# Vector engine: scheduling of the weight-tile splits around the second layer's mixer output heads

A Trainium2 kernel in raw Bass, reviewed for correctness before it was run.

## The reference

~~~python
import math
import jax
import jax.numpy as jnp
from jax import lax
import numpy as np
D_MODEL = 1024
BATCH = 1
SEQ = 256
DEPTH = 2
HEAD_DIM = 64
N_HEADS_GDN = 6
N_HEADS_DSW = 6
N_HEADS_SB = 4
D_GDN = N_HEADS_GDN * HEAD_DIM
D_DSW = N_HEADS_DSW * HEAD_DIM
D_SB = N_HEADS_SB * HEAD_DIM
D_MIX = D_GDN + D_DSW + D_SB
CONV_WIDTH = 4
GDN_CHUNK = 64
DSW_CONFIGS = ((128, 1), (512, 4), (2048, 16))
SB_BLOCK = 128
D_FF = 2816
N_EXPERTS = 8
TOP_K = 2
MOE_D_FF = 3584
PLE_DIM = 256
N_DENSE = (DEPTH + 1) // 2
N_MOE = DEPTH // 2
RMS_EPS = 1e-6
IN_SPLITS = (D_GDN,) * 4 + (N_HEADS_GDN,) * 2 + (D_DSW,) * 3 + (D_SB,) * 3
D_IN = 4 * D_GDN + 2 * N_HEADS_GDN + 3 * D_DSW + 3 * D_SB
kernel_name = 'hybrid_gdn_dilated_stickbreaking_moe'
F32 = jnp.float32
def rms_norm(x, w):
    xf = x.astype(F32)
    y = xf * lax.rsqrt(jnp.mean(xf * xf, axis=-1, keepdims=True) + RMS_EPS)
    return (y * w.astype(F32)).astype(x.dtype)
def l2_normalize(x):
    xf = x.astype(F32)
    return xf * lax.rsqrt(jnp.sum(xf * xf, axis=-1, keepdims=True) + RMS_EPS)
def to_heads(t, n_heads):
    b, s, _ = t.shape
    return t.reshape(b, s, n_heads, -1).transpose(0, 2, 1, 3)
def from_heads(t):
    b, h, s, d = t.shape
    return t.transpose(0, 2, 1, 3).reshape(b, s, h * d)
def causal_depthwise_conv(x, w):
    c = x.shape[-1]
    y = lax.conv_general_dilated(
        x, w.astype(x.dtype)[:, None, :], window_strides=(1,),
        padding=[(CONV_WIDTH - 1, 0)], dimension_numbers=('NWC', 'WIO', 'NWC'),
        feature_group_count=c)
    return jax.nn.silu(y)
def gated_delta_rule(q, k, v, g, beta):
    b, h, s, dk = q.shape
    dv = v.shape[-1]
    c = GDN_CHUNK
    n = s // c
    def chunks(t):
        t = t.astype(F32).reshape(b, h, n, c, *t.shape[3:])
        return jnp.moveaxis(t, 2, 0)
    q = chunks(q) * (dk ** -0.5)
    k, v, g, beta = chunks(k), chunks(v), chunks(g), chunks(beta)
    G = jnp.cumsum(g, axis=-1)
    idx = jnp.arange(c)
    causal = idx[:, None] >= idx[None, :]
    strict = idx[:, None] > idx[None, :]
    decay = jnp.exp(jnp.where(causal, G[..., :, None] - G[..., None, :], -jnp.inf))
    kk = jnp.einsum('nbhid,nbhjd->nbhij', k, k)
    tri = jnp.where(strict, beta[..., :, None] * kk * decay, 0.0) + jnp.eye(c, dtype=F32)
    rhs = jnp.concatenate([v * beta[..., None], k * (beta * jnp.exp(G))[..., None]], axis=-1)
    sol = lax.linalg.triangular_solve(tri, rhs, left_side=True, lower=True, unit_diagonal=True)
    u, w = sol[..., :dv], sol[..., dv:]
    qk = jnp.einsum('nbhid,nbhjd->nbhij', q, k) * decay
    q_dec = q * jnp.exp(G)[..., None]
    k_dec = k * jnp.exp(G[..., -1:] - G)[..., None]
    g_tot = jnp.exp(G[..., -1])[..., None, None]
    def step(state, xs):
        u_n, w_n, qk_n, q_n, k_n, gt_n = xs
        v_new = u_n - jnp.einsum('bhcd,bhde->bhce', w_n, state)
        o_n = jnp.einsum('bhcd,bhde->bhce', q_n, state) + jnp.einsum('bhij,bhje->bhie', qk_n, v_new)
        state = state * gt_n + jnp.einsum('bhcd,bhce->bhde', k_n, v_new)
        return state, o_n
    s0 = jnp.zeros((b, h, dk, dv), F32)
    _, o = lax.scan(step, s0, (u, w, qk, q_dec, k_dec, g_tot))
    return jnp.moveaxis(o, 0, 2).reshape(b, h, s, dv)
def gdn_mixer(q, k, v, z, a, bl, conv_w, a_log, dt_bias, norm_w):
    qkv = causal_depthwise_conv(jnp.concatenate([q, k, v], axis=-1), conv_w)
    q, k, v = jnp.split(qkv, 3, axis=-1)
    q = l2_normalize(to_heads(q, N_HEADS_GDN))
    k = l2_normalize(to_heads(k, N_HEADS_GDN))
    v = to_heads(v, N_HEADS_GDN)
    g = -jnp.exp(a_log.astype(F32)) * jax.nn.softplus(a.astype(F32) + dt_bias.astype(F32))
    beta = jax.nn.sigmoid(bl.astype(F32))
    o = gated_delta_rule(q, k, v, g.transpose(0, 2, 1), beta.transpose(0, 2, 1))
    o = from_heads(rms_norm(o, norm_w))
    return (o * jax.nn.silu(z.astype(F32))).astype(z.dtype)
def alibi_slopes(n):
    return 2.0 ** (-8.0 * (jnp.arange(n, dtype=F32) + 1.0) / n)
def dilated_window_attention(q, k, v, slopes, window, dilation):
    b, h, s, d = q.shape
    r = dilation
    span = window // dilation
    blk = span
    L = s // r
    nb = -(-L // blk)
    lp = nb * blk
    def sub(t):
        t = t.reshape(b, h, L, r, d).transpose(0, 1, 3, 2, 4)
        t = jnp.pad(t, ((0, 0), (0, 0), (0, 0), (0, lp - L), (0, 0)))
        return t.reshape(b, h, r, nb, blk, d)
    def with_prev(t):
        prev = jnp.pad(t[:, :, :, :-1], ((0, 0), (0, 0), (0, 0), (1, 0), (0, 0), (0, 0)))
        return jnp.concatenate([prev, t], axis=4)
    qb = sub(q)
    kc, vc = with_prev(sub(k)), with_prev(sub(v))
    scores = jnp.einsum('bhrnqd,bhrnkd->bhrnqk', qb, kc).astype(F32) * (d ** -0.5)
    qi = jnp.arange(blk)[:, None]
    ki = jnp.arange(2 * blk)[None, :]
    dist = qi - ki + blk
    n_idx = jnp.arange(nb)[:, None, None]
    valid = (dist >= 0) & (dist <= span) & (n_idx * blk + ki - blk >= 0)
    bias = -slopes[:, None, None, None, None] * (dist * r).astype(F32)
    scores = jnp.where(valid, scores + bias, -jnp.inf)
    m = jnp.max(scores, axis=-1, keepdims=True)
    e = jnp.exp(scores - m)
    den = jnp.sum(e, axis=-1, keepdims=True)
    o = jnp.einsum('bhrnqk,bhrnkd->bhrnqd', e, vc.astype(F32)) / den
    lse = (m + jnp.log(den))[..., 0]
    def unsub(t):
        t = t.reshape(b, h, r, lp, *t.shape[5:])[:, :, :, :L]
        t = jnp.moveaxis(t, 2, 3)
        return t.reshape(b, h, s, *t.shape[4:])
    return unsub(o), unsub(lse)
def dsw_mixer(q, k, v):
    slopes = alibi_slopes(N_HEADS_DSW)
    outs = []
    lses = []
    for window, dilation in DSW_CONFIGS:
        o_c, lse_c = dilated_window_attention(q, k, v, slopes, window, dilation)
        outs.append(o_c)
        lses.append(lse_c)
    wts = jax.nn.softmax(jnp.stack(lses, axis=0), axis=0)
    return jnp.sum(wts[..., None] * jnp.stack(outs, axis=0), axis=0)
def stick_breaking_attention(q, k, v):
    b, h, s, d = q.shape
    nb = s // SB_BLOCK
    kf = k.astype(F32)
    vf = v.astype(F32)
    qb = jnp.moveaxis(q.astype(F32).reshape(b, h, nb, SB_BLOCK, d), 2, 0) * (d ** -0.5)
    key_pos = jnp.arange(s)
    def block(args):
        q_blk, start = args
        z = jnp.einsum('bhqd,bhkd->bhqk', q_blk, kf)
        t = start + jnp.arange(SB_BLOCK)
        before = key_pos[None, :] < t[:, None]
        log_keep = jnp.where(before, jax.nn.log_sigmoid(-z), 0.0)
        suffix = lax.cumsum(log_keep, axis=3, reverse=True) - log_keep
        a = jnp.where(before, jnp.exp(jax.nn.log_sigmoid(z) + suffix), 0.0)
        return jnp.einsum('bhqk,bhkd->bhqd', a, vf)
    o = lax.map(block, (qb, jnp.arange(nb) * SB_BLOCK))
    return jnp.moveaxis(o, 0, 2).reshape(b, h, s, d)
def token_mixers(hn, w_in, conv_w, a_log, dt_bias, gdn_norm_w, dsw_norm_w, sb_norm_w, w_out):
    proj = hn @ w_in
    cuts = [int(c) for c in np.cumsum(IN_SPLITS)[:-1]]
    (gq, gk, gv, gz, ga, gb, dq, dk, dv, sq, sk, sv) = jnp.split(proj, cuts, axis=-1)
    o_gdn = gdn_mixer(gq, gk, gv, gz, ga, gb, conv_w, a_log, dt_bias, gdn_norm_w)
    o_dsw = dsw_mixer(to_heads(dq, N_HEADS_DSW), to_heads(dk, N_HEADS_DSW), to_heads(dv, N_HEADS_DSW))
    o_dsw = from_heads(rms_norm(o_dsw, dsw_norm_w))
    o_sb = stick_breaking_attention(to_heads(sq, N_HEADS_SB), to_heads(sk, N_HEADS_SB), to_heads(sv, N_HEADS_SB))
    o_sb = from_heads(rms_norm(o_sb, sb_norm_w))
    o = jnp.concatenate([o_gdn.astype(hn.dtype), o_dsw.astype(hn.dtype), o_sb.astype(hn.dtype)], axis=-1)
    return o @ w_out
def swiglu(x, w1, w3, w2):
    return (jax.nn.silu(x @ w1) * (x @ w3)) @ w2
def moe_swiglu(x, router_w, w1, w3, w2):
    logits = (x @ router_w).astype(F32)
    top_val, top_idx = lax.top_k(logits, TOP_K)
    top_w = jax.nn.softmax(top_val, axis=-1)
    gates = jnp.sum(jax.nn.one_hot(top_idx, N_EXPERTS, dtype=F32) * top_w[..., None], axis=-2)
    y = jnp.zeros(x.shape, F32)
    for e in range(N_EXPERTS):
        y = y + gates[..., e:e + 1] * swiglu(x, w1[e], w3[e], w2[e]).astype(F32)
    return y.astype(x.dtype)
def setup_inputs(seed: int = 0) -> dict:
    key = jax.random.key(seed)
    ks = jax.random.split(key, 24)
    def nrm(k, shape, scale):
        return scale * jax.random.normal(k, shape, F32)
    dt = jnp.exp(jax.random.uniform(ks[6], (DEPTH, N_HEADS_GDN), F32, math.log(1e-3), math.log(1e-1)))
    return {
        'x': nrm(ks[0], (BATCH, SEQ, D_MODEL), 1.0),
        'p': nrm(ks[1], (DEPTH, BATCH, SEQ, PLE_DIM), 1.0),
        'attn_norm_w': 1.0 + nrm(ks[2], (DEPTH, D_MODEL), 0.02),
        'w_in': nrm(ks[3], (DEPTH, D_MODEL, D_IN), D_MODEL ** -0.5),
        'conv_w': nrm(ks[4], (DEPTH, CONV_WIDTH, 3 * D_GDN), CONV_WIDTH ** -0.5),
        'a_log': jnp.log(jax.random.uniform(ks[5], (DEPTH, N_HEADS_GDN), F32, 1.0, 16.0)),
        'dt_bias': dt + jnp.log(-jnp.expm1(-dt)),
        'gdn_norm_w': 1.0 + nrm(ks[7], (DEPTH, HEAD_DIM), 0.02),
        'dsw_norm_w': 1.0 + nrm(ks[8], (DEPTH, HEAD_DIM), 0.02),
        'sb_norm_w': 1.0 + nrm(ks[9], (DEPTH, HEAD_DIM), 0.02),
        'w_out': nrm(ks[10], (DEPTH, D_MIX, D_MODEL), D_MIX ** -0.5),
        'ffn_norm_w': 1.0 + nrm(ks[11], (DEPTH, D_MODEL), 0.02),
        'ffn_w1': nrm(ks[12], (N_DENSE, D_MODEL, D_FF), D_MODEL ** -0.5),
        'ffn_w3': nrm(ks[13], (N_DENSE, D_MODEL, D_FF), D_MODEL ** -0.5),
        'ffn_w2': nrm(ks[14], (N_DENSE, D_FF, D_MODEL), D_FF ** -0.5),
        'router_w': nrm(ks[15], (N_MOE, D_MODEL, N_EXPERTS), D_MODEL ** -0.5),
        'moe_w1': nrm(ks[16], (N_MOE, N_EXPERTS, D_MODEL, MOE_D_FF), D_MODEL ** -0.5),
        'moe_w3': nrm(ks[17], (N_MOE, N_EXPERTS, D_MODEL, MOE_D_FF), D_MODEL ** -0.5),
        'moe_w2': nrm(ks[18], (N_MOE, N_EXPERTS, MOE_D_FF, D_MODEL), MOE_D_FF ** -0.5),
        'ple_proj': nrm(ks[19], (DEPTH, PLE_DIM, D_MODEL), PLE_DIM ** -0.5),
        'ple_norm_w': 1.0 + nrm(ks[20], (DEPTH, D_MODEL), 0.02),
        'ple_gate': nrm(ks[21], (DEPTH, D_MODEL, D_MODEL), D_MODEL ** -0.5),
        'final_norm_w': 1.0 + nrm(ks[22], (D_MODEL,), 0.02),
    }
def reference(x, p, attn_norm_w, w_in, conv_w, a_log, dt_bias, gdn_norm_w, dsw_norm_w,
              sb_norm_w, w_out, ffn_norm_w, ffn_w1, ffn_w3, ffn_w2, router_w, moe_w1,
              moe_w3, moe_w2, ple_proj, ple_norm_w, ple_gate, final_norm_w):
    h = x
    for i in range(DEPTH):
        hn = rms_norm(h, attn_norm_w[i])
        h = h + token_mixers(hn, w_in[i], conv_w[i], a_log[i], dt_bias[i], gdn_norm_w[i],
                             dsw_norm_w[i], sb_norm_w[i], w_out[i])
        hn = rms_norm(h, ffn_norm_w[i])
        j = i // 2
        if i % 2 == 0:
            h = h + swiglu(hn, ffn_w1[j], ffn_w3[j], ffn_w2[j])
        else:
            h = h + moe_swiglu(hn, router_w[j], moe_w1[j], moe_w3[j], moe_w2[j])
        gate = jax.nn.sigmoid(rms_norm(h, ple_norm_w[i]) @ ple_gate[i])
        h = h + (p[i] @ ple_proj[i]) * gate
    return rms_norm(h, final_norm_w)
_drawn_inputs = setup_inputs
def setup_inputs(seed=0):
    import zlib
    import numpy as np
    out = dict(_drawn_inputs(seed))
    spreads = {}
    factors = {'gdn_norm_w': 18.714,
     'dsw_norm_w': 8.245,
     'sb_norm_w': 9.881,
     'ple_norm_w': 200.0,
     'final_norm_w': 22.621,
     'ffn_norm_w': 4.719}
    for name, (base, spread) in spreads.items():
        noise = np.random.default_rng([zlib.crc32(name.encode()), seed]).standard_normal(out[name].shape)
        drawn = base * np.exp(spread * noise) if base else spread * noise
        out[name] = jnp.asarray(drawn.astype(out[name].dtype))
    for name, factor in factors.items():
        out[name] = (out[name] * factor).astype(out[name].dtype)
    return out
~~~

## The kernel before

This version passed the check below.

Parts that the change does not touch are left out, as marked.

~~~python
from contextlib import ExitStack
import numpy as np
import concourse.bass as bass
from concourse import mybir
ALU = mybir.AluOpType
ACT = mybir.ActivationFunctionType
F32 = mybir.dt.float32
F32R = mybir.dt.float32r
I32 = mybir.dt.int32
AX_X = mybir.AxisListType.X
P = 128
T, D = 256, 1024
NB = T // P
KC = D // P
DEPTH = 2
HD = 64
HG, HW, HS = 6, 6, 4
DG, DW, DS = HG * HD, HW * HD, HS * HD
CONV = 4
FF = 2816
NF = FF // P
NE, TOPK, MFF = 8, 2, 3584
NJ = MFF // 512
PLE = 256
EPS = 1e-6
SCALE = HD ** -0.5
SLOPES = [2.0 ** (-8.0 * (i + 1.0) / HW) for i in range(HW)]
WINDOWS = ((128, 1), (512, 4), (2048, 16))
FAR = -1e30
MORE = T * TOPK // (P + 1)
NI = NE + MORE + 1
FIRST = 4
RING = 6
LEAD = 4
SLOT = 2048
GS, GW = 4, 384
HEAD_PARTS = ((DG, HW, 0), (0, HG, NB * HW), (DG + DW, HS, NB * (HW + HG)))
OUT_CHUNKS = (3, 4, 5, 0, 1, 2, 6, 7)
OUT_TILES = ((0, 2, 1), (2, 1, 1), (3, 2, 3), (5, 1, 3), (6, 2, 2))
NLEV = 7
SMALL = 4
SIDE = 1 << SMALL
NBLK = P // SIDE
NSYS = NB * HG
NPAIR = NSYS * NBLK
CQ = 9
CA = 10
# ... lines 48 to 80 left out
EARLY, LATE = (0, 1), (2, 3)
ASIDE = (("exp", (-1, -1, -1, 0, 0, 0)), ("E", (0, 0, 1, 2, 2, 3)), ("F", (1, 1, 2, 3, 3, 3)), ("log1p", (3,)),
         ("squares", (3,)), ("gate", (6,)), ("softplus", (7, 7, 7, 7)), ("scales", (8,)), ("CS", (11, 11, 11, 11)),
         ("splits", (7, 10)))
WHO_ASIDE = {"E": "v", "F": "v", "CS": "v"}
# ... lines 86 to 152 left out
def ple_tiles(t):
    L = 0
# ... lines 155 to 232 left out
def plan_loads(tiles):
# ... lines 234 to 264 left out
    def group(ph, j, kinds="AB"):
        for kind in kinds:
            ahead = ("LG",) if (kind, ph) == ("A", "first") else None
            add((kind, ph, j, 0), (kind, ph, j), signal=True, behind=ahead)
            add((kind, ph, j, 1), (kind, ph, j), behind=ahead)
    def rest_of_item(ph):
        for j in range(1, NJ):
# ... lines 272 to 306 left out
CONSTS = {}
# ... lines 308 to 313 left out
NCONST = _at
def shape_constants():
# ... lines 316 to 325 left out
    put("slots", np.tile(i, (P, 1)))
# ... lines 327 to 338 left out
    put("lower8", np.tile((np.arange(NE)[None, :] < np.arange(NE)[:, None]).reshape(1, -1), (P, 1)))
    put("expert", np.tile(np.arange(NE), (P, 1)))
    put("item", np.tile(np.arange(MORE + 1), (P, 1)))
# ... lines 342 to 344 left out
COL_NORM = lambda occ: occ * KC
COL_CONV = 3 * DEPTH * KC
COL_ROUTER = COL_CONV + DEPTH * CQ * CONV
NCOL = COL_ROUTER + KC * NE
ROW_ALOG, ROW_DT = 0, DEPTH * HG
ROW_HN = lambda L, i: 2 * DEPTH * HG + (L * 3 + i) * HD
NROW = 2 * DEPTH * HG + DEPTH * 3 * HD
def build(nc, x, stream, experts, columns, rows, final_w, consts, out):
# ... lines 353 to 361 left out
    with ExitStack() as ctx:
        def sb(name, shape, dt=F32):
            return ctx.enter_context(nc.sbuf_tensor(name, shape, dt))
        def sem(name):
            return ctx.enter_context(nc.semaphore(name))
        ps = ctx.enter_context(nc.psum_tensor("ps", [P, 8, 512], F32))
        with nc.sbuf_tensor("raw", [P, RING, SLOT], F32) as raw:
            pass
        wlo = sb("wlo", [P, RING, SLOT], F32R)
        with nc.sbuf_tensor("upper", [P, RING, SLOT], F32) as upper:
# ... lines 372 to 378 left out
        with nc.sbuf_tensor("attn", [P, 2 * KC * T], F32) as attn:
# ... lines 380 to 382 left out
        with nc.sbuf_tensor("scores", [P, 4 * T + 384], F32) as scores:
# ... lines 384 to 394 left out
        x_rows = nc.dram_tensor("x_rows", (T, D), F32, kind="Internal").ap()
        y_rows = nc.dram_tensor("y_rows", (1 + NI * P, D), F32, kind="Internal").ap()
        m_rows, xt_rows, x_inv_rows = (nc.dram_tensor(n, (NSYS * (P + 1), P), F32, kind="Internal").ap()
                                       for n in ("m_rows", "xt_rows", "x_inv_rows"))
        slots_dram = nc.dram_tensor("slots_dram", (P * NI, 1), I32, kind="Internal").ap()
# ... lines 400 to 560 left out
        class Split:
# ... lines 562 to 569 left out
            def one_more(self, it):
# ... lines 571 to 573 left out
                self.next += 1
            def ahead(self, count):
                for _ in range(count):
                    self.one_more(None)
# ... lines 578 to 845 left out
        def _(act):
# ... lines 847 to 883 left out
            def mixers(L):
# ... lines 885 to 940 left out
                def beside(kind, k):
# ... lines 942 to 954 left out
                    elif kind == "splits":
                        split.ahead(1)
                def grown(k):
                    drained(act, ("CS", L, k), "v")
# ... lines 959 to 974 left out
                for k in range(HS):
                    filled(act, ("Z", L, k))
                    nc.scalar.activation(es(L, k), bank(("Z", L, k), 0, 384), ACT.Abs, scale=SCALE)
                    nc.scalar.mul(zs(k), bank(("Z", L, k), 0, 384), SCALE).then_inc(s_free["a"], 1)
                split.ahead(1)
                beside("exp", 0)
                token_major(L, 2)
# ... lines 982 to 1018 left out
                nc.scalar.copy(o[:, 0, 0:DG], bank(("O0", L), 0, DG)).then_inc(s_free["a"], 1)
                split.ahead(1)
                turned_output(4)
                head_roots(1)
                split.ahead(1)
                turned_output(2)
                turned_output(3)
# ... lines 1026 to 1028 left out
                if L:
                    split.ahead(1)
                    ple_products(0, 0)
                squares_of(3 * L + 1, 1)
# ... lines 1033 to 1176 left out
        def _(dve):
# ... lines 1178 to 1203 left out
                drained(dve, ("J", L, 1, 0), "a")
                xa = area("xa").rearrange("p (b h) -> p b h", b=NB)
                dt = rws[:, ROW_DT + L * HG:ROW_DT + (L + 1) * HG].unsqueeze(1).broadcast_to([P, NB, HG])
                nc.vector.tensor_tensor(xa, ab[:, :, 0:HG], dt, ALU.add).then_inc(st.sem, st.up())
                nc.vector.tensor_scalar(area("em", 12, 12).rearrange("p (b h) -> p b h", b=NB), ab[:, :, HG:2 * HG], -1.0,
                                        None, ALU.mult).then_inc(st.sem, st.up())
                nc.vector.tensor_copy(area("em", 24, 6), rws[:, ROW_ALOG + L * HG:ROW_ALOG + (L + 1) * HG]).then_inc(
                    st.sem, st.up())
                step()
                nc.vector.scalar_tensor_tensor(out=area("em", 0, 12), in0=area("xa"), scalar=-1.0, in1=area("xa"),
                                               op0=ALU.mult, op1=ALU.min).then_inc(s_gin, 1)
                dve.wait_ge(s_gexp, L + 1)
                nc.vector.tensor_scalar(area("e1"), area("em", 0, 24), 1.0, None, ALU.add).then_inc(s_gadd, 1)
                dve.wait_ge(s_gadd, L + 1)
                nc.vector.reciprocal(area("beta"), area("e1", 12, 12)).then_inc(st.sem, st.up())
                dve.wait_ge(s_gln, L + 1)
                nc.vector.scalar_tensor_tensor(out=area("xa"), in0=area("xa"), scalar=0.0, in1=area("lnp"), op0=ALU.max,
                                               op1=ALU.add).then_inc(st.sem, st.up())
                step()
                ea = area("em", 24, 6).unsqueeze(1).broadcast_to([P, NB, HG])
                nc.vector.scalar_tensor_tensor(out=area("g").rearrange("p (b h) -> p b h", b=NB), in0=xa, scalar=-1.0,
                                               in1=ea, op0=ALU.mult, op1=ALU.mult).then_inc(s_g, 1)
            def decays(L):
                filled(dve, ("G", L))
                nc.vector.tensor_copy(area("gc"), bank(("G", L), 0, 18)).then_inc(s_free["v"], 1)
                drained(dve, ("G", L), "v")
                nc.vector.tensor_copy(area("gx", 0, 6), area("gc", 6, 6)).then_inc(st.sem, st.up())
                nc.vector.tensor_tensor(area("gx", 6, 6), area("gc", 12, 6), area("gc", 0, 6),
                                        ALU.subtract).then_inc(st.sem, st.up())
                step()
                nc.vector.tensor_scalar(area("gx"), area("gx"), 0.0, None, ALU.min).then_inc(s_gx, 1)
                for g in range(GS):
                    filled(dve, ("R", L, g))
                    for k, b, at in group_heads(g):
                        ins = nc.vector.tensor_scalar(dec[:, system_at(k, b)],
                                                      bank(("R", L, g), at, P), area("gc", b * HG + k, 1), 0.0,
                                                      ALU.subtract, ALU.min)
                    ins.then_inc(s_free["v"], 1)
            def convolved(L, t):
                dve.wait_ge(s_scaled, 7 * L + t + 1)
                chunks = [c for c in (2 * t, 2 * t + 1) if c < CQ]
                for tap in range(CONV):
                    for c in chunks:
                        w = col(COL_CONV + (L * CQ + c) * CONV + tap)
                        if tap == 0:
                            ins = nc.vector.tensor_scalar(qkv[:, c, :], xc[:, c, 0:T], w, None, ALU.mult)
                        else:
                            ins = nc.vector.scalar_tensor_tensor(out=qkv[:, c, :], in0=xc[:, c, tap:tap + T], scalar=w,
                                                                 in1=qkv[:, c, :], op0=ALU.mult, op1=ALU.add)
                        if tap < CONV - 1:
                            ins.then_inc(st.sem, st.up())
                        else:
                            ins.then_inc(s_conv, 1)
                    if tap < CONV - 1:
                        step()
            def squares_of_qk(L):
                dve.wait_ge(s_silu, 3 * L + 2)
                nc.vector.tensor_tensor(squares, area("qkv", 0, 1536), area("qkv", 0, 1536), ALU.mult).then_inc(s_sq, 1)
            def key_factors(L):
                filled(dve, ("N2", L))
                nc.vector.tensor_scalar(area("n2"), bank(("N2", L), 0, 24), EPS, None, ALU.add).then_inc(s_free["v"], 1)
                drained(dve, ("N2", L), "v")
                nc.vector.tensor_scalar(area("enq").rearrange("p (b h) -> p b h", b=NB), query_squares, HD * EPS, None,
                                        ALU.mult).then_inc(s_n2, 1)
                rk = area("xa").rearrange("p (b h) -> p b h", b=NB)
                nc.vector.reciprocal(rk, key_squares).then_inc(st.sem, st.up())
                step()
                nc.vector.tensor_tensor(area("beta"), area("beta"), area("xa"), ALU.mult).then_inc(s_beta, 1)
            def keys_with_keys(L):
                if L == 0:
                    dve.wait_ge(s_cst, 16)
                dve.wait_ge(s_beta, L + 1)
                for g in range(GS):
                    filled(dve, ("KK", L, g))
                    dve.wait_ge(s_dec, GS * L + g + 1)
                    for k, b, at in group_heads(g):
                        ins = nc.vector.scalar_tensor_tensor(out=mt[:, system_at(k, b)], in0=bank(("KK", L, g), at, P),
                                                             scalar=area("beta", b * HG + k, 1),
                                                             in1=dec[:, system_at(k, b)], op0=ALU.mult, op1=ALU.mult)
                    ins.then_inc(s_free["v"], 1)
            def queries_with_keys(L):
                for g in range(GS):
                    filled(dve, ("QK", L, g))
                    drained(dve, ("KK", L, g), "v")
                    d = dec[:, GW * g:GW * g + GW]
                    nc.vector.scalar_tensor_tensor(out=d, in0=bank(("QK", L, g), 0, GW), scalar=SCALE, in1=d, op0=ALU.mult,
                                                   op1=ALU.mult).then_inc(s_free["v"], 1)
            def decayed_keys(L):
                filled(dve, ("V", L, 2))
                dve.wait_ge(s_eg, L + 1)
                nc.vector.tensor_tensor(heads(kd), heads(bank(("V", L, 2), 0, DG)), per_head(area("eg", 6, 6)),
                                        ALU.mult).then_inc(s_free["v"], 1)
            def late_channels(L, t):
                drained(dve, ("I", L, t), "a")
                for c in (2 * t, 2 * t + 1):
                    if c < CQ + CA:
                        ins = nc.vector.tensor_tensor(channel(c), channel(c), rrow, ALU.mult)
                ins.then_inc(s_late, 1)
            def biased_scores(L):
                for j in range(2):
                    for k in range(3 * j, 3 * j + 3):
                        filled(dve, ("D", L, k))
                        nc.vector.scalar_tensor_tensor(out=prob(L, k), in0=cc("dist"), scalar=SLOPES[k] / SCALE,
                                                       in1=bank(("D", L, k), 0, 384), op0=ALU.mult,
                                                       op1=ALU.add).then_inc(s_free["v"], 1)
                    drained(dve, ("D", L, 3 * j + 2), "v")
                    some = slice(3 * j, 3 * j + 3)
                    nc.vector.reduce_max(area("rden", 3 * j, 3), three_heads(L, j)[:, :, 0:P], AX_X).then_inc(st.sem, st.up())
                    nc.vector.reduce_max(area("rden", HW + 3 * j, 3), three_heads(L, j)[:, :, P:384], AX_X).then_inc(
                        st.sem, st.up())
                    step()
                    nc.vector.tensor_scalar(area("nm").rearrange("p (b h) -> p b h", b=NB)[:, :, some],
                                            area("rden").rearrange("p (b h) -> p b h", b=NB)[:, :, some], -SCALE, None,
                                            ALU.mult).then_inc(s_nm, 1)
            def delta(L):
                def beside(kind, k):
                    if kind == "E":
                        filled(dve, ("E", L, k))
                        nc.vector.tensor_tensor(prob(L, k), bank(("E", L, k), 0, 384), cc("mult"),
                                                ALU.mult).then_inc(s_free["v"], 1)
                    elif kind == "F":
                        filled(dve, ("F", L, k))
                        f = bank(("F", L, k), 0, NB * (HD + 1)).rearrange("p (b e) -> p b e", b=NB)
                        nc.vector.reciprocal(area("rden", 2 * k, 2), f[:, :, HD]).then_inc(st.sem, st.up())
                        step()
                        nc.vector.tensor_tensor(o[:, :, DG + HD * k:DG + HD * k + HD], f[:, :, 0:HD],
                                                per_head(area("rden", 2 * k, 2), NB), ALU.mult).then_inc(s_free["v"], 1)
                    elif kind == "squares":
                        drained(dve, ("F", L, HW - 1), "v")
                        head_squares(L, 0)
                    elif kind == "scales":
                        head_scales(L, 0)
                    elif kind == "gate":
                        dve.wait_ge(s_zg, L + 1)
                        for b in range(NB):
                            z = zt[:, b, :].rearrange("p (h e) -> p h e", h=HG)
                            nc.vector.scalar_tensor_tensor(out=z, in0=z, scalar=HD ** 0.5, in1=head_weight(L, 0)[:, b],
                                                           op0=ALU.mult, op1=ALU.mult).then_inc(st.sem, st.up())
                    elif kind == "softplus":
                        dve.wait_ge(s_zl, L + 1)
                        nc.vector.scalar_tensor_tensor(out=es(L, k), in0=zs(k), scalar=0.0, in1=es(L, k),
                                                       op0=ALU.max, op1=ALU.add).then_inc(st.sem, st.up())
                        step()
                        nc.vector.tensor_tensor(es(L, k), es(L, k), cc("earlier"), ALU.mult).then_inc(s_sps, 1)
                    elif kind == "CS":
                        filled(dve, ("CS", L, k))
                        nc.vector.tensor_tensor(zs(k), zs(k), bank(("CS", L, k), 0, 384),
                                                ALU.subtract).then_inc(s_free["v"], 1)
                        if k == 2:
                            causal(0)
                def causal(k):
                    dve.wait_ge(s_ze, HS * L + k + 1)
                    nc.vector.scalar_tensor_tensor(out=zs(k), in0=zs(k), scalar=1.0, in1=cc("earlier"),
                                                   op0=ALU.min, op1=ALU.mult).then_inc(s_aT, 1)
                for lev in range(SMALL, NLEV):
                    for g in range(GS):
                        at = slice(GW * g, GW * g + GW)
                        last = lev == NLEV - 1
                        key = ("Y" if last else "X", L, lev, g)
                        filled(dve, key)
                        v = joined((xt if last else xi)[:, at], lev, int(last))
                        nc.vector.tensor_tensor(v, v, packed(bank(key, 0, GW // 2), lev), ALU.subtract).then_inc(s_free["v"], 1)
                        for kind, k in aside(lev, g):
                            beside(kind, k)
                turned_output(L, 0)
                turned_output(L, 1)
                filled(dve, ("W0", L))
                nc.vector.tensor_tensor(heads(vn[:, 0, :]), heads(bank(("W0", L), 0, DG)), per_head(area("beta", 0, 6)),
                                        ALU.mult).then_inc(s_free["v"], 1)
                for k in range(1, HS):
                    causal(k)
                split.ahead(1)
                for parity in range(2):
                    key = (f"KS{parity}", L)
                    filled(dve, key)
                    nc.vector.tensor_tensor(rr.rearrange("p (q two e) -> p q two e", two=2, e=HD)[:, :, parity, :],
                                            heads(bank(key, 0, 3 * HD), 3), per_head(area("eg", 0, 6)[:, parity::2], 3),
                                            ALU.mult).then_inc(s_free["v"], 1)
                drained(dve, ("KS1", L), "v")
                dve.wait_ge(s_vt, NB * L + 2)
                nc.vector.tensor_tensor(rr, vt[:, 1, :], rr, ALU.subtract).then_inc(s_rr, 1)
                drained(dve, ("U", L), "a")
                head_squares(L, 2)
                split.ahead(1)
                filled(dve, ("W1", L))
                nc.vector.tensor_tensor(heads(vn[:, 1, :]), heads(bank(("W1", L), 0, DG)), per_head(area("beta", 6, 6)),
                                        ALU.mult).then_inc(s_free["v"], 1)
                head_scales(L, 2)
                filled(dve, ("O1", L))
                drained(dve, ("QS1", L), "a")
                nc.vector.scalar_tensor_tensor(out=o[:, 1, 0:DG], in0=qs, scalar=SCALE, in1=bank(("O1", L), 0, DG),
                                               op0=ALU.mult, op1=ALU.add).then_inc(s_free["v"], 1)
            def output_heads(L):
                drained(dve, ("O0", L), "a")
                drained(dve, ("O1", L), "v")
                head_squares(L, 1)
                turned_output(L, 4)
                v, _ = head_columns(1)
                nc.vector.tensor_tensor(v, v, zt[:, :, :], ALU.mult).then_inc(st.sem, st.up())
                head_scales(L, 1)
                turned_output(L, 2)
                turned_output(L, 3)
                split.ahead(2)
            def head_columns(n):
                first, count, _ = HEAD_PARTS[n]
                return o[:, :, first:first + count * HD], count
            def head_squares(L, n):
                v, count = head_columns(n)
                width = NB * count
                nc.vector.tensor_tensor(osq[n].rearrange("p (b c) -> p b c", b=NB), v, v, ALU.mult).then_inc(
                    st.sem, st.up())
                step()
                total = nc.vector.tensor_reduce(area("ss", HEAD_PARTS[n][2], width), osq[n].rearrange("p (h e) -> p h e", e=HD),
                                                AX_X, ALU.add)
                if n == 1:
                    total.then_inc(st.sem, st.up())
                    step()
                    nc.vector.tensor_tensor(area("ss", 32 + HEAD_PARTS[n][2], width), area("ss", HEAD_PARTS[n][2], width),
                                            area("enq"), ALU.add).then_inc(s_oss, 1)
                else:
                    total.then_inc(s_oss, 1)
            def head_weight(L, n):
                w = rws[:, ROW_HN(L, n):ROW_HN(L, n) + HD]
                return w.unsqueeze(1).unsqueeze(1).broadcast_to([P, NB, HG if n < 2 else HS, HD])
            def head_scales(L, n):
                v, count = head_columns(n)
                start = HEAD_PARTS[n][2]
                if n == 0:
                    dve.wait_ge(s_ors, L + 1)
                else:
                    dve.wait_ge(s_osr, 2 * L + (2 if n == 1 else 1))
                    nc.vector.reciprocal(area("rs", start, NB * count), area("ss", 32 + start, NB * count)).then_inc(
                        st.sem, st.up())
                step()
                for b in range(NB):
                    vb = heads(v[:, b, :], count)
                    ins = nc.vector.tensor_tensor(vb, vb, per_head(area("rs", start + b * count, count), count), ALU.mult)
                    if n == 1:
                        if b:
                            ins.then_inc(s_o, 1)
                    else:
                        ins.then_inc(st.sem, st.up())
                if n != 1:
                    step()
                    v = v.rearrange("p b (h e) -> p b h e", h=count)
                    nc.vector.tensor_tensor(v, v, head_weight(L, 1 if n == 0 else 2), ALU.mult).then_inc(s_o, 1)
            def turned_output(L, c):
                first, count, _ = OUT_TILES[c]
                drained(dve, ("OT", L, c), "a")
                at = slice(T * first, T * first + T * count)
                nc.vector.tensor_tensor(xl[:, at], bank(("OT", L, c), 0, T * count), xh[:, at].bitcast(F32),
                                        ALU.subtract).then_inc(s_free["v"], 1)
            def add_to_residual(key, b, m, it=None):
                filled(dve, key, it)
                v = h[:, b, 512 * m:512 * m + 512]
                nc.vector.tensor_tensor(v, v, bank(key), ALU.add).then_inc(s_free["v"], 1)
            def mixers(L):
                if L:
                    residual_ready(dve, 3 * L, 1, 1, None)
                nc.vector.memset(xc[:, :, 0:3], 0.0).then_inc(st.sem, st.up())
                step()
                if L == 0:
                    turned_residual(0, EARLY)
                    split.behind(("T", 0, 3), most=1)
                turned_residual(3 * L, LATE)
                split.behind(("T", 3 * L, 3))
                gates(L)
                split.behind(("J", L, 1, 0))
                for t in range(3):
                    convolved(L, t)
                    split.behind(("I", L, t))
                decays(L)
                squares_of_qk(L)
                split.behind(("I", L, 3))
                split.behind(("I", L, 4))
                key_factors(L)
                split.behind(("I", L, 5))
                keys_with_keys(L)
                convolved(L, 3)
                split.behind(("I", L, 6))
                convolved(L, 4)
                queries_with_keys(L)
                split.behind(("I", L, 7))
                late_channels(L, 7)
                split.behind(("I", L, 8))
                decayed_keys(L)
                late_channels(L, 8)
                late_channels(L, 9)
                split.behind(("I", L, 9))
                biased_scores(L)
                split.ahead(2)
                delta(L)
                output_heads(L)
                for m in range(2):
                    for b in range(NB):
                        add_to_residual(("WO", L, b, m), b, m)
                    if L and m:
                        split.ahead(1)
                    if m == 0:
                        split.behind(("WO", L, 1, m))
                    turned_residual(3 * L + 1, (EARLY, LATE)[m])
                if L == 0:
                    split.behind(("WO", L, 1, 1))
            def ple(L, items=None):
                turned_residual(3 * L + 2, EARLY, items)
                turned_residual(3 * L + 2, LATE, items)
                split.behind(("PP", L, 1, 1), items)
                for m in range(2):
                    for b in range(NB):
                        drained(dve, ("PG", L, b, m), "a", items)
                        if m:
                            dve.wait_ge(s_ple, 4 * L + b + 1)
                        nc.vector.tensor_tensor(sgp[b], sig[b], bank(("PP", L, b, m)), ALU.mult).then_inc(s_free["v"], 1)
                        drained(dve, ("PP", L, b, m), "v", items)
                        v = h[:, b, 512 * m:512 * m + 512]
                        nc.vector.tensor_tensor(v, v, sgp[b], ALU.add).then_inc(s_ple, 1)
                    if m == 0:
                        split.behind(("PG", L, 1, m), items)
                        if L == 0:
                            turned_residual(3, EARLY)
            dve.wait_ge(s_in, 16)
            dve.wait_ge(s_small, 48)
            nc.vector.memset(dva[:, :, :, HD], 1.0).then_inc(st.sem, st.up())
            mixers(0)
            row_of_rstd(("RB", DEPTH))
            for f in range(NF):
                filled(dve, ("H", f))
                nc.vector.tensor_tensor(ffs[f % 2], bank(("H", f), 0, T), rrow, ALU.mult).then_inc(s_ffa, 1)
                dve.wait_ge(s_ffs, f + 1)
                if f >= 2:
                    dve.wait_ge(s_ffg, f - 1)
                nc.vector.tensor_tensor(ffp[f % 2], ffs[f % 2], bank(("H", f), T, T), ALU.mult).then_inc(s_free["v"], 1)
                drained(dve, ("H", f), "v")
                nc.vector.tensor_copy(gh[:, f % 2, :], ffp[f % 2]).then_inc(st.sem, st.up())
                step()
                nc.vector.tensor_tensor(gl[:, f % 2, :], ffp[f % 2], gh[:, f % 2, :].bitcast(F32),
                                        ALU.subtract).then_inc(s_ffg, 1)
                split.behind(("H", f))
            for m in range(2):
                for b in range(NB):
                    filled(dve, ("Y2", b, m))
                    v = h[:, b, 512 * m:512 * m + 512]
                    nc.vector.scalar_tensor_tensor(out=v, in0=bank(("Y2", b, m)), scalar=area("rstd", b, 1), in1=v,
                                                   op0=ALU.mult, op1=ALU.add).then_inc(s_free["v"], 1)
            split.behind(("Y2", 1, 1))
            ple(0)
            dve.wait_ge(s_router, 1)
            nc.vector.tensor_tensor(rl, cols[:, COL_ROUTER:NCOL], rh.bitcast(F32), ALU.subtract).then_inc(s_router, 1)
            mixers(1)
            dve.wait_ge(s_rstd, 5)
            def gathered(when, it):
                for half in range(2):
                    drained(dve, ("GA", when, half), "a", it)
                    for q in range(4):
                        k = 4 * half + q
                        ins = nc.vector.scalar_tensor_tensor(out=xl[:, P * k:P * k + P], in0=bank(("GA", when, half), P * q, P),
                                                             scalar=col(COL_NORM(4) + k),
                                                             in1=xh[:, P * k:P * k + P].bitcast(F32), op0=ALU.mult,
                                                             op1=ALU.subtract)
                    ins.then_inc(s_free["v"], 1)
            def product(ph, j, it):
                drained(dve, ("A", ph, j), "a", it)
                filled(dve, ("B", ph, j), it)
                nc.vector.tensor_tensor(mg[j % 2], ms[j % 2], bank(("B", ph, j)), ALU.mult).then_inc(s_free["v"], 1)
            def first_selection():
                for b in range(NB):
                    ins = nc.vector.tensor_scalar(pick[:, b, :], cc("slots"), 1.0, pos1[:, b, 0:1], ALU.add, ALU.is_equal)
                ins.then_inc(s_pick, 1)
            def last_selection(i):
                for b in range(NB):
                    ins = nc.vector.tensor_scalar(pickg[:, b, :], cc("slots"), posi[:, b, bass.ds(i, 1)],
                                                  gati[:, b, bass.ds(i, 1)], ALU.is_equal, ALU.mult)
                ins.then_inc(s_pick, 1)
            def row_numbers():
                nc.vector.tensor_copy(token[:, :], cc("token")).then_inc(st.sem, st.up())
                nc.vector.tensor_scalar(ranked[:, 0], rank, 0.5, None, ALU.is_lt).then_inc(st.sem, st.up())
                nc.vector.tensor_scalar(past, pos1, P + 0.5, None, ALU.is_gt).then_inc(st.sem, st.up())
                nc.vector.scalar_tensor_tensor(out=moved, in0=oidx, scalar=float(NE), in1=cc("expert"), op0=ALU.add,
                                               op1=ALU.subtract).then_inc(st.sem, st.up())
                step()
                nc.vector.tensor_tensor(ranked[:, 1], sel, ranked[:, 0], ALU.subtract).then_inc(st.sem, st.up())
                nc.vector.tensor_tensor(item_of, past, moved.unsqueeze(1).broadcast_to([P, NB, NE]),
                                        ALU.mult).then_inc(st.sem, st.up())
                nc.vector.scalar_tensor_tensor(out=past, in0=past, scalar=-float(P), in1=pos1, op0=ALU.mult,
                                               op1=ALU.add).then_inc(st.sem, st.up())
                step()
                nc.vector.tensor_tensor(item_of, item_of, cc("expert").unsqueeze(1).broadcast_to([P, NB, NE]),
                                        ALU.add).then_inc(st.sem, st.up())
                step()
                for k in range(TOPK):
                    nc.vector.tensor_tensor(chosen[:, 0, k], ranked[:, k], item_of, ALU.mult).then_inc(st.sem, st.up())
                    nc.vector.tensor_tensor(chosen[:, 1, k], ranked[:, k], past, ALU.mult).then_inc(st.sem, st.up())
                    nc.vector.tensor_tensor(chosen[:, 2, k], ranked[:, k], gate, ALU.mult).then_inc(st.sem, st.up())
                step()
                for a in range(3):
                    nc.vector.tensor_reduce(of_rank[:, a], chosen[:, a], AX_X, ALU.add).then_inc(st.sem, st.up())
                nc.vector.tensor_scalar(y_limit, tabf[:, MORE + 3:MORE + 4], -0.5, None, ALU.add).then_inc(st.sem, st.up())
                step()
                item, place_in, g = (of_rank[:, a].rearrange("p k b -> p (k b)") for a in range(3))
                nc.vector.tensor_copy(row_gate, g).then_inc(st.sem, st.up())
                nc.vector.scalar_tensor_tensor(out=slot_row, in0=place_in, scalar=float(NI), in1=item, op0=ALU.mult,
# ... lines 1605 to 2339 left out
def kernel(**inputs):
# ... lines 2341 to 2396 left out
    for name, v in given.items():
        v = np.ascontiguousarray(v)
        arrays[f"in_{name}"] = v
        args[name] = nc.dram_tensor(f"in_{name}", v.shape, mybir.dt.from_np(v.dtype), kind="ExternalInput").ap()
    out = nc.dram_tensor("out", (T, D), F32, kind="ExternalOutput").ap()
# ... lines 2402 to 2405 left out
~~~

## The change

Each streamed weight tile is split into a high and a low part in a six-slot ring before the tensor engine uses it. In the second layer, the vector engine has a gap after it scales the delta-rule heads, while their transposes run and the scalar engine copies them. The change puts one more tile split into that gap, so that less splitting remains around the output projection and the residual that follows it.

~~~diff
--- before.py
+++ after.py
@@ -1400,8 +1400,10 @@
                 turned_output(L, 4)
                 v, _ = head_columns(1)
                 nc.vector.tensor_tensor(v, v, zt[:, :, :], ALU.mult).then_inc(st.sem, st.up())
                 head_scales(L, 1)
+                if L:
+                    split.ahead(1)
                 turned_output(L, 2)
                 turned_output(L, 3)
                 split.ahead(2)
             def head_columns(n):
~~~

## The check

The check is the build for the chip, then a run in the instruction-level simulator with its race detector on. The run must end, and the outputs must be finite and agree with the reference within bounds. The ways it can end:

A. it passes
B. a data race: two accesses to the same memory (SBUF, PSUM or DRAM) that nothing orders, a PSUM bank conflict among them
C. a semaphore race: a wait that different increments can meet, or an increment or clear that is not ordered with a wait and can change what the wait sees
D. deadlock or hang: instructions wait on each other for ever, whether the build finds the cycle, the simulator stops, or the run times out
E. NaN or inf turns up in an output or on the way
F. wrong values: finite, but they differ from the reference by more than the check allows
G. a read of memory that was never written or still holds another tile's data, or an access out of bounds
H. the build refuses the kernel: no space, an operand or instruction that the hardware rules do not allow, or a check of the builder such as low-precision accumulation
I. the chip stops the program with an error

## The review, before the run

**What moves.** For `L == 1` only, `output_heads` gets one more `split.ahead(1)`, between `head_scales(L, 1)` and `turned_output(L, 2)`. The split arithmetic, operands and addresses are unchanged. `one_more` still takes tiles in order through `self.next += 1`, so tile n still gives the n-th completion. Only the place in the vector engine's program changes.

**Memory and races.** `raw` is allocated, released and followed by `wlo` of the same shape, so the low part appears to replace the raw tile in its slot. A split must then follow the load and the scalar engine's high part wherever it stands. The same `ahead` path with `it=None` already runs at least six times per layer, so its waits are proven. `xl`, `xh`, `o` and `zt` are not ring memory. No PSUM bank is touched by the new call. Safe.

**Step semaphore.** `head_scales(L, 1)` ends with `ins.then_inc(s_o, 1)` for b = 1. That precedes the new call, so the transposes of the delta-rule heads are released before any stall in it.

**Numerics, shapes, space.** Same operations on the same tiles. Nothing new is allocated.

**Progress.** This is the real question. Vector and scalar queues are strict FIFO (the Trainium skill, "TensorE: Matmul & The Clock Gate"), so a split that waits blocks all later work of its engine. A vector split of tile n needs three things:
- tile n loaded, which with `RING = 6` means tile n-6 has been consumed;
- the scalar engine's high part of tile n;
- neither of those depending on later vector work.

Let X be the vector engine's next tile after `split.behind(("I", L, 9))`. Before the change it runs `ahead(2)`, `ahead(1)`, `ahead(1)`, then `ahead(2)` after `turned_output(L, 3)`. It therefore reaches tile X+5 before the first `add_to_residual`. The line `if L and m: split.ahead(1)` adds one more after the m = 1 residual.

After the change, the inserted call takes X+4 and the following `ahead(2)` takes X+5 and X+6. All of these now precede any second-layer `add_to_residual`.

**The inserted call itself.** The scalar engine makes its own fifth ahead call (one after Z, two in "splits", one after O0, one after `head_roots(1)`) before its `turned_output(2)`. If its base is at least X, tile X+4 has a high part and a free slot there. It probably goes through.

**Tile X+6.** The scalar engine's next visible `ahead` is `if L: split.ahead(1)`, beside `ple_products(0, 0)`. It comes after three omitted lines and just before `squares_of(3 * L + 1, 1)`. Those lines very likely hold residual work for the first half, such as `squares_of(..., 0)` or the early transposes. That work needs `add_to_residual(("WO", L, b, 0))`, which the vector engine reaches only after X+6.

If so, the vector engine waits for a high part while the scalar engine waits for the residual, and neither moves. The old seventh vector split stood after both residual halves, which looks like a deliberate pairing with that scalar call.

**Can `behind` absorb it?** `split.behind(("WO", L, 1, m))` looks limit-based, since `("T", 0, 3)` is called twice in layer 0, once with `most=1`. If it used to split at least one tile here, the total after it is unchanged.

A rough count goes against this. With `LEAD = 4`, the point after I9 stands four tiles past that group, and six aheads bring it to about ten. Four tiles of w_out (8 chunks × 1024 / 2048) follow the remaining J tiles. With at most four of those, the limit for WO m = 0 is no further than X+5. Then `behind` does nothing, and the later `if L and m` call would also ask for X+7.

**Least trusted place.** The unchanged `split.ahead(2)` at the end of `output_heads`: its second tile is now one further on, while the scalar engine's schedule has not moved. The omitted scalar lines and the `Split` body leave some doubt.

Chances: A 0.33, B 0.02, C 0.01, D 0.60, E 0.005, F 0.015, G 0.01, H 0.005, I 0.005.

Forecast: D

## The result

The version deadlocked.

~~~text
DeadlockException: Deadlock detected!
simulate(): machine quiescent with 33 timeline(s) still parked — deadlock:
  core 0 I-1835: parked on SemWait { wait: SyncWait { sync_type: semaphore, id: 120, ant_name: Some("row_squares_summed"), wait_mode: sem_ge_imm, wait_value: Some(20), wait_reg: None }, receive_overhead_ns: 35 }
  core 0 I-1837: parked on DeviceAcquire { device: Engine { engine: Pool, component: WAIT_STAGE }, role: OTHER, parts: DeviceParts { mask: 65535, mode: 0 } }
  core 0 I-1839: parked on DeviceAcquire { device: Engine { engine: Pool, component: WAIT_STAGE }, role: OTHER, parts: DeviceParts { mask: 65535, mode: 0 } }
  core 0 I-1841: parked on DeviceAcquire { device: Engine { engine: Pool, component: WAIT_STAGE }, role: OTHER, parts: DeviceParts { mask: 65535, mode: 0 } }
  core 0 I-248: parked on SemWait { wait: SyncWait { sync_type: semaphore, id: 110, ant_name: Some("psum_filled"), wait_mode: sem_ge_imm, wait_value: Some(275), wait_reg: None }, receive_overhead_ns: 0 }
  core 0 I-2614: parked on DeviceAcquire { device: Engine { engine: Activation, component: WAIT_STAGE }, role: OTHER, parts: DeviceParts { mask: 65535, mode: 0 } }
  core 0 I-2614: parked on SemWait { wait: SyncWait { sync_type: semaphore, id: 114, ant_name: Some("psum_drained_by_vector"), wait_mode: sem_ge_imm, wait_value: Some(170), wait_reg: None }, receive_overhead_ns: 8 }
  core 0 I-2616: parked on DeviceAcquire { device: Engine { engine: Activation, component: WAIT_STAGE }, role: OTHER, parts: DeviceParts { mask: 65535, mode: 0 } }
  core 0 I-2618: parked on DeviceAcquire { device: Engine { engine: Activation, component: WAIT_STAGE }, role: OTHER, parts: DeviceParts { mask: 65535, mode: 0 } }
  core 0 I-2619: parked on DeviceAcquire { device: Engine { engine: Activation, component: WAIT_STAGE }, role: OTHER, parts: DeviceParts { mask: 65535, mode: 0 } }
  core 0 I-2621: parked on DeviceAcquire { device: Engine { engine: Activation, component: WAIT_STAGE }, role: OTHER, parts: DeviceParts { mask: 65535, mode: 0 } }
  core 0 I-2622: parked on DeviceAcquire { device: Engine { engine: Activation, component: WAIT_STAGE }, role: OTHER, parts: DeviceParts { mask: 65535, mode: 0 } }
  core 0 I-2624: parked on DeviceAcquire { device: Engine { engine: Activation, component: WAIT_STAGE }, role: OTHER, parts: DeviceParts { mask: 65535, mode: 0 } }
  core 0 I-2626: parked on DeviceAcquire { device: Engine { engine: Activation, component: WAIT_STAGE }, role: OTHER, parts: DeviceParts { mask: 65535, mode: 0 } }
[cut]
~~~

## The repair

A later version passed the same check. Against the failing version:

~~~diff
--- before.py
+++ after.py
@@ -1399,19 +1399,19 @@
                 head_squares(L, 1)
                 turned_output(L, 4)
                 v, _ = head_columns(1)
                 nc.vector.tensor_tensor(v, v, zt[:, :, :], ALU.mult).then_inc(st.sem, st.up())
                 head_scales(L, 1)
                 if L:
                     split.ahead(1)
                 turned_output(L, 2)
                 turned_output(L, 3)
-                split.ahead(2)
+                split.ahead(1 if L else 2)
             def head_columns(n):
                 first, count, _ = HEAD_PARTS[n]
                 return o[:, :, first:first + count * HD], count
             def head_squares(L, n):
                 v, count = head_columns(n)
                 width = NB * count
                 nc.vector.tensor_tensor(osq[n].rearrange("p (b c) -> p b c", b=NB), v, v, ALU.mult).then_inc(
                     st.sem, st.up())
                 step()
~~~

## Why

**The fault.** The failing version adds `if L: split.ahead(1)` in `output_heads` but leaves `split.ahead(2)` at its end. In the second layer the vector engine therefore splits one tile more before the attention output is added to the residual.

Let X be its next tile after `split.behind(("I", L, 9))`. Before the change it took 2 in `mixers`, 1 + 1 in `delta` and 2 in `output_heads`, so tiles X to X+5. With the insertion, the new call takes X+4 and the final pair takes X+5 and X+6.

**Code order on the vector engine:**
- `head_scales(L, 1)`
- the new call, X+4
- `turned_output(L, 2)` and `(L, 3)`
- `split.ahead(2)`, X+5 and X+6
- the first `add_to_residual(("WO", L, b, m), b, m)`, which increments `s_free["v"]`

**Code order on the scalar engine:**
- its splits up to the one after `head_roots(1)`
- `turned_output(2)` and `turned_output(3)`
- three omitted lines
- `if L: split.ahead(1)`
- `squares_of(3 * L + 1, 1)`

The vector engine appears to wait at X+6 for a split or a slot that needs scalar progress. The scalar engine waits for a vector drain that, by the count below, stands after X+6. Neither queue can pass its head.

**The message.** Activation is parked on `psum_drained_by_vector` at 170. The visible vector code gives 63 increments in layer 0, 22 + 4 in the dense part, 4 in `ple(0)`, and 59 in layer 1 before its first WO addition. That makes 152.

If omitted code adds 17, then 170 is exactly that first addition. Four drains for each of four turned residuals plus one for `row_of_rstd` would give 17, but those bodies are omitted, so this is a fit and not a proof.

I-1835 is parked on `row_squares_summed` at 20; its line names no engine, but the instructions with the next ids queue for Pool's wait stage. At four sums per norm, 20 completes the fifth norm, index 4, which is `3 * L + 1` for L = 1. That agrees with a scalar engine stopped before `squares_of(3 * L + 1, 1)` is done.

**The repair.** `split.ahead(1 if L else 2)` is the only changed line. The second layer is back to six ahead splits before the first residual addition, and X+6 returns to a place after it. The cycle is cured, not silenced: no check is altered.

The inserted call stays and passes. It takes the same X+4 in the same place as in the failing version, so neither that call nor its position is the fault. The surplus split is. Layer 0 keeps 2 and never had the insertion.

**Not settled.** The vector engine's own parked line is not in the printed part of the message. X+6 may lack its high part, or its load, whose slot last held tile X (`RING = 6`). The `psum_filled` 275 waiter may be the loader held by the ring, but its engine is not named.

The printed lines do not exclude a stall at the later `if L and m: split.ahead(1)`, which would take X+7. The 170 count and the Pool wait favour X+6.

## On a chip

It would hang on a chip too (not run): the waits appear to form a cycle of program order and semaphore counts, which no timing would resolve, and by the Trainium skill, "TensorE: Matmul & The Clock Gate", the ScalarE and VectorE queues are strict FIFO, so nothing behind the blocked instruction can release it. The skill's "Debugging Trainium Hangs" lists an unsatisfiable set of semaphore waits as a cause of hangs, ended by the execution timeout.

## The review in hindsight

The forecast was right. The deciding step was the running count: "the inserted call takes X+4 and the following `ahead(2)` takes X+5 and X+6", set against the first `add_to_residual`. It also judged that the inserted call probably goes through and named the unchanged `split.ahead(2)` as least trusted. The repair keeps the first and shortens the second.

One gap remains in the scalar account. It lists five ahead calls from a base of "at least X", which at base X covers only X to X+4. The passing version already split X+5 before the residual, so, if each vector split needs the scalar high part, the scalar engine must have had one more, from a base further on or from an omitted line. Using that known pass as a calibration would have fixed the scalar side at X+5 or beyond and made the argument about X+6 tighter.

The `LEAD` and `w_out` estimate for `split.behind` was rough. The repair is consistent with its conclusion but does not confirm its figures.

## What to carry to other kernels

When a call that advances an in-order counter over shared slots is added, sum all such calls up to the next point where another engine depends on this one, for each layer or trip separately. The earlier passing version gives a total known to work there; a move that does not cross that point keeps it, though the moved call's own waits must still be checked, while a bare insertion pushes every later unconditional call one item further on, until a limit-based call absorbs it. The call that blocks may then be an unchanged one further down, so compare its new item with what the partner engine has prepared by then.
